# A change to a kernel

A Trainium2 kernel in raw Bass. Each change is traced through the code before it is run; then its result is given, and at the end why.

## The inputs

From the reference program:

~~~python
D_MODEL = 1024
BATCH = 1
SEQ = 512
DEPTH = 4
N_MIXERS = 3
N_HYENA = (DEPTH + 2) // 3
N_ATTN = (DEPTH + 1) // 3
N_POOL = DEPTH // 3
EPS = 1e-6
HY_ORDER = 2
HY_SHORT = 3
HY_EMB = 33
HY_BANDS = (HY_EMB - 1) // 2
HY_FW = 64
HY_INNER = 2
HY_TARGET = 1e-2
HY_FAST_PCT = 0.3
HY_SLOW_PCT = 1.5
HY_MIN_DECAY = math.log(HY_TARGET) / HY_SLOW_PCT
HY_MAX_DECAY = math.log(HY_TARGET) / HY_FAST_PCT
HEAD_DIM = 64
N_HEADS = D_MODEL // HEAD_DIM
N_KV = N_HEADS // 4
GROUP = N_HEADS // N_KV
WINDOW = 128
BLOCK = 128
REL_BUCKETS = 32
REL_MAX_DIST = 128
POOL_WINDOWS = (2, 4, 8, 16)
POOL_GROUP = D_MODEL // len(POOL_WINDOWS)
D_FF = -(-8 * D_MODEL // (3 * 256)) * 256
DEPTH_2 = 1
GRID_W = 64
CTX_LEN = 256
N_MOD = 6
GDN_HEADS = 8
GDN_DK = 128
GDN_DV = 128
GDN_CONV = 5
GDN_CHUNK = 64
DT_MIN = 0.001
DT_MAX = 0.1
GDN_QKV_W = GDN_HEADS * (2 * GDN_DK + GDN_DV)
MLA_HEADS = 8
MLA_Q_LORA = 384
MLA_KV_LORA = 256
MLA_NOPE = 128
MLA_ROPE = 64
MLA_V = 128
Q_BLOCK = 128
def setup_inputs(seed=0):
    out = dict(first_inputs(seed))
    for name, value in second_inputs(seed + 1).items():
        if name != "x":
            out[name + "_2"] = value
    return out
def setup_inputs(seed=0):
    import zlib
    import numpy as np
    out = dict(_drawn_inputs(seed))
    spreads = {}
    factors = {'norm_mix': 3.016,
     'hy_b_in': 4.097,
     'hy_conv_b': 3.91,
     'hy_f_b1': 4.809,
     'hy_f_bi': 2.696,
     'hy_f_freq': 8.0,
     'at_q_gain': 8.0,
     'at_k_gain': 8.0,
     'at_sink': 8.0,
     'pl_b': 4.071,
     'pl_scale': 4.428,
     'ctx_2': 5.533,
     'b_mod_2': 7.116,
     'norm_attn_2': 8.0,
     'norm_mlp_2': 26.87,
     'gdn_out_norm_2': 26.031,
     'mla_q_a_norm_2': 23.404,
     'mla_kv_a_norm_2': 30.733,
     'w_uq_2': 3.117,
     'q_norm_2': 24.578,
     'k_norm_2': 26.15}
    for name, (base, spread) in spreads.items():
        noise = np.random.default_rng([zlib.crc32(name.encode()), seed]).standard_normal(out[name].shape)
        drawn = base * np.exp(spread * noise) if base else spread * noise
        out[name] = jnp.asarray(drawn.astype(out[name].dtype))
    for name, factor in factors.items():
        out[name] = (out[name] * factor).astype(out[name].dtype)
    return out
~~~

## The kernel

This version passes the check below. Parts that the changes do not touch are left out, as marked.

~~~python
from contextlib import ExitStack
import math
import numpy as np
import concourse.bass as bass
from concourse import mybir
F32 = mybir.dt.float32
F32R = mybir.dt.float32r
ALU = mybir.AluOpType
ACT = mybir.ActivationFunctionType
AX_X = mybir.AxisListType.X
P = 128
T = 512
TC = 256
D = 1024
DT = D // P
# ... lines 16 to 24 left out
NB = T // P
HEADS, KVH, HD = 16, 4, 64
# ... lines 27 to 33 left out
MK = TC + T
# ... lines 35 to 42 left out
    at, out = 0, {}
# ... lines 44 to 72 left out
assert NTAB2 + 3 * 1024 + 256 + 192 + 64 <= NTAB
# ... lines 74 to 121 left out
def second_block_blocks():
    two = 2 * DT * P
    out = [("beta_decay", P, DT * 32)] + [("gdn_qk", P, two), ("gdn_vz", P, two)] * GH
    out += [("mla_down", P, two)] * 3 + ([("mla_up", P, 17 * P)] + [("mod", P, two)] * 2) * PAIRS
    out += [("mod", P, two)] * 8 + [("merge", P, two)] * 16 + [("w_out", P, two)] * 4
    return out + ([("mlp_in", P, two)] * 4 + [("mlp_out", P, DT * P)] * DT) * 4
# ... lines 128 to 130 left out
    at, out = 0, []
    for _, rows, cols in blocks:
# ... lines 133 to 148 left out
    at, out = 0, {}
# ... lines 150 to 158 left out
    def add(table, *names):
        for name in names:
            table[name] = len(table)
# ... lines 162 to 185 left out
MLA_UNITS = 32
def mla_mod_block(j):
    return 3 + 3 * (j // 2) + 1 + j % 2 if j < 8 else 7 + j
def mla_tiles():
    acc, aux = {}, {}
    def add(table, *names):
        for name in names:
            table[name] = len(table)
    add(aux, "rope_turn")
    for p in range(PAIRS):
        if p:
            add(aux, ("sums", p - 1))
        add(acc, *[("k", p, j) for j in range(4)])
        if p:
            add(aux, *[("rows", p - 1, j) for j in range(4)], ("turn", p - 1), ("mod", 2 * p - 2), ("mod", 2 * p - 1))
        else:
# ... lines 202 to 218 stand in the diff
    if gain[0] == "norm_ffn":
        return "ffn"
    return "attention" if gain[1] // DT % 3 else "hyena"
def run(handlers, schedule):
    for name, arg in schedule:
        handlers[name](arg)
def key_range(nb):
    return max(0, (nb - 1) * P), min(T, (nb + 2) * P)
def build_program(nc, stream, vecs, tabs, tabs2, x_in, ctx_in, first_mods, scratch, x_keep, diag, solved_t, solved_n, out, schedule):
# ... lines 228 to 230 left out
    with ExitStack() as stack:
# ... lines 232 to 249 left out
        tab = lines("tab", NTAB)
        ones = lines("ones", P)
        ident = lines("ident", P)
# ... lines 253 to 262 left out
        HOLD = DT * TC + DT * T + 8 * UNITS * GH
# ... lines 264 to 298 left out
        def carve(*sizes):
# ... lines 300 to 311 left out
            assert at <= WORK, (at, WORK)
# ... lines 313 to 319 left out
        fwd = {name: TB("fwd")[:, P * j:P * (j + 1)] for j, name in enumerate(FWD)}
# ... lines 321 to 329 left out
        acc_full = sem("acc_full")
# ... lines 331 to 408 left out
        max_set = sem("max_set")
        mprob_set = sem("mprob_set")
# ... lines 411 to 432 left out
        (qk, v_tm, PT, o_at, bias, sq_qk, root_qk, L, top, inv_sum) = carve(
            (12, T), (NB, 256), (2, 4, WIN), (DT, T), (HEADS, WIN), (2, T), (2, T), (2, 4, WIN), (8, 4), (2, 4, P))
        at_L2 = 12 * T + NB * 256 + 8 * WIN + DT * T + HEADS * WIN
# ... lines 436 to 440 left out
        (_, pb, cv, sq2, Em, A2, Tt, Tn, tm, kbufs, Sst, Rv, vn, vd, oacc, osq, Y6) = carve(
            (1, HOLD), (3, SPAN + 4), (3, SPAN), (2, SPAN), (2, 2, P), (2, UNITS, P), (UNITS, P), (UNITS, P), (2, UNITS, P),
            (2, SPAN), (2, 2, P), (2, P), (2, P), (2, P), (2, T), (1, T), (CH, 2 * SUB))
# ... lines 444 to 455 left out
        _, o_mla, kn, vm, qn = carve((1, HOLD), (DT, T), (8, MK), (CH, 8 * P), (8, T))
        cq = o_mla[:, 0:3, :]
        mla_scratch = o_mla.rearrange("p a b -> p (a b)")
        krot, q_sq = mla_scratch[:, 3 * T:3 * T + MK], o_mla[:, 5:8, :]
        PTm = work[:, 0:2 * MK].rearrange("p (a b c) -> p a b c", a=2, b=CH)
        k_sq = work[:, 0:2 * MK].rearrange("p (a b) -> p a b", a=2)
        vm_flat = vm.rearrange("p a b -> p (a b)")
        ckv_raw, ckv_sq, krsq = sq2, cv[:, 1:3, :], cv[:, 0, :]
        cq_sq = A2.rearrange("p a u i -> p (a u i)")[:, 0:3 * T].rearrange("p (a b) -> p a b", a=3)
        x_flat = x.rearrange("p a b -> p (a b)")
        qr, ropt = x[:, 0:4, :], x[:, 7, :]
        kr = [x_flat[:, 4 * T:4 * T + MK], x_flat[:, 4 * T + MK:4 * T + 2 * MK],
              gates.rearrange("p a b -> p (a b)")[:, 0:MK], kbuf2[:, 0:MK]]
        mla_tab = tab[:, NTAB2:NTAB]
        ckv = mla_tab[:, 0:2 * MK].rearrange("p (a b) -> p a b", a=2)
        Pm = mla_tab[:, 2 * MK:4 * MK].rearrange("p (a b) -> p a b", a=2)
        at = 4 * MK
        q_scale, q_scale_neg = mla_tab[:, at:at + 32], mla_tab[:, at + 32:at + 64]
        kr_mean, q_eps, ckv_col = mla_tab[:, at + 64:at + 70], mla_tab[:, at + 72:at + 76], mla_tab[:, at + 80:at + 86]
        norm_col = mla_tab[:, at + 88:at + 108]
        mtop = mla_tab[:, at + 112:at + 128].rearrange("p (a b) -> p a b", a=2)
        mod_col = [mla_tab[:, at + 128:at + 384], work[:, WORK - 256:WORK]]
        gsig, gpart = carve((2, T), (2, T))
        y_mix = [mla_tab[:, T * k:T * (k + 1)] for k in range(7)] + [gates.rearrange("p a b -> p (a b)")[:, 0:T]]
        SEQ, CTX = slice(TC + 4, SPAN), slice(0, TC)
        KSEQ, KCTX = slice(TC, MK), slice(0, TC)
        (_, pool_rows) = carve((1, 4 * DT * P + DT * T), (NB, D))
        def bank(t, aux=False):
            return banks[t % BANKS + (BANKS if aux else 0)]
# ... lines 485 to 490 left out
        def _(sp):
# ... lines 492 to 508 left out
                    n["acc"] += tiles
# ... lines 510 to 512 left out
                    n["acc"] += tiles
# ... lines 514 to 546 left out
            def attention(s):
                linear(6, 2)
                n["acc"] += NB
# ... lines 550 to 566 left out
            def gdn(_):
# ... lines 568 to 571 left out
                for t in range(LAST):
# ... lines 573 to 585 left out
                    for b in range(4):
                        bs = slice(SUB * b, SUB * (b + 1))
# ... lines 588 to 594 left out
                    for d in range(2):
                        rows = slice(32 * d, 32 * d + 24)
                        us = slice(CH * d, CH * (d + 1))
# ... lines 598 to 604 left out
                    for b in range(4):
                        bs = slice(SUB * b, SUB * (b + 1))
                        sp.dma_start(Tt[bs, :, bs], solved_t[:, b].rearrange("u j i -> j u i")).then_inc(blocks_in, 16)
                        sp.dma_start(Tn[bs, :, bs], solved_n[:, b].rearrange("u j i -> j u i")).then_inc(blocks_in, 16)
            def mla(_):
                for p in range(PAIRS):
                    load((acc_full, n["acc"] + MLA_ACC["v", p, CH - 1] + 1))
# ... lines 612 to 617 left out
                n["acc"] += len(MLA_ACC)
# ... lines 619 to 632 left out
        def _(pool):
            nc.gpsimd.memset(ones[:], 1.0)
            nc.gpsimd.memset(ident[:], 0.0).then_inc(consts_set, 1)
            pool.wait_ge(consts_set, 1)
            nc.gpsimd.affine_select(out=ident[:], in_=ident[:], compare_op=ALU.not_equal, fill=1.0, base=0,
# ... lines 638 to 765 left out
        def _(pe):
# ... lines 767 to 1022 left out
            def attention(s):
# ... lines 1024 to 1055 left out
                def scores(u):
                    nb, g = u // KVH, u % KVH
                    lo, hi = key_range(nb)
                    for hh in range(4):
                        h = 4 * g + hh
                        r = slice(64 * (h % 2), 64 * (h % 2) + 64)
                        b = open_acc()
                        mm(b[:, 0:hi - lo], qk[r, h // 2, nb * P:(nb + 1) * P], qk[r, 8 + g, lo:hi],
                           start=True, stop=True).then_inc(acc_full, 1)
# ... lines 1065 to 1076 left out
                def values(u):
                    nb, g = u // KVH, u % KVH
# ... lines 1079 to 1114 left out
            def pool_mixer(s):
                first, first_acc = n["xn"] - DT, acc.n
# ... lines 1117 to 1208 left out
            def gdn(_):
# ... lines 1210 to 1345 left out
                def sums(t):
# ... lines 1347 to 1350 left out
                    if h < GH:
                        pe.wait_ge(square_set, 2 * h + 2)
                        for j, (row, c) in enumerate([(0, c) for c in range(2, CH)] + [(1, c) for c in range(CH)]):
                            at = chunk_at(c)
                            ins = mm(b[:, j:j + 1], sq2[:, row, at:at + P], ones[:, 0:1], start=True, stop=True)
                    if 0 <= o < GH:
                        pe.wait_ge(osq_set, o + 1)
                        for j in range(NB):
                            ins = mm(b[:, 10 + j:11 + j], osq[:, 0, P * j:P * (j + 1)], ones[:, 0:1], start=True, stop=True)
                    ins.then_inc(a_full, 1)
                def rows(name, h, t, first, count_):
                    pe.wait_ge(col_set, t + 1)
                    b = a_tile(name, h)
                    for j in range(count_):
                        ins = mm(b[:, P * j:P * (j + 1)], ncol[:, first + j:first + j + 1].broadcast_to([P, P]), ident[:],
# ... lines 1366 to 1463 left out
            def mla(_):
                pe.wait_ge(head_set, GH)
                first_acc, first_aux = acc.n, aux.n
                half = TB2("half").rearrange("p (d i) -> p d i", d=2)
                parts = ((KSEQ, range(2, CH)), (KCTX, range(2)))
                def acc_tile(*name):
                    assert acc.n - first_acc == MLA_ACC[name], name
                    return open_acc()
                def aux_tile(name):
                    assert aux.n - first_aux == MLA_AUX[name], name
                    return open_aux()
                def acc_out(*name):
                    drained(acc, acc_drained, first_acc + MLA_ACC[name])
                def aux_out(*name):
                    drained(aux, aux_drained, first_aux + MLA_AUX[name])
                def column(b, at, pieces):
                    for j, (src, rhs) in enumerate(pieces):
                        ins = mm(b[:, at:at + 1], src, rhs, start=(j == 0), stop=(j == len(pieces) - 1))
                    return ins
                def chunk(c):
                    return slice(P * c, P * (c + 1))
                def rows(name, col, first, j):
                    b = aux_tile(name)
                    for c in parts[j][1]:
                        at = c - parts[j][1].start
                        ins = mm(b[:, P * at:P * (at + 1)], col[:, first + c:first + c + 1].broadcast_to([P, P]), ident[:],
                                 start=True, stop=True)
                    ins.then_inc(aux_full, 1)
                def k_proj(p, w):
                    if p == 0:
                        pe.wait_ge(ckv_ready, 1)
                    for i in range(2):
                        for j in range(2):
                            part = parts[j][0]
                            b = acc_tile("k", p, 2 * i + j)[:, 0:part.stop - part.start]
# ... lines 1499 to 1501 left out
                def q_proj(p, w):
                    for j in range(3):
                        b = acc_tile("q", p, j)
# ... lines 1505 to 1507 left out
                def v_proj(p, w):
                    wv = w[:, 13:17, :].rearrange("p w m -> p (w m)").rearrange("p (k m) -> p k m", k=2)
                    for c in range(CH):
                        b = acc_tile("v", p, c)
                        for k in range(2):
                            ins = mm(b[:, 0:2 * P], ckv[:, k, chunk(c)], wv[:, k, :], start=(k == 0), stop=(k == 1))
                        ins.then_inc(acc_full, 1)
                def sums(p):
                    pe.wait_ge(mla_sq, 9 + 7 * (p + 1))
                    b = aux_tile(("sums", p))
                    for i in range(2):
                        for c in range(4):
                            column(b, 4 * i + c, [(q_sq[:, i, chunk(c)], ones[:, 0:1]), (q_sq[:, 2, chunk(c)], half[:, i, 0:1])])
                    for i in range(2):
                        for c in range(CH):
                            ins = column(b, 8 + CH * i + c, [(k_sq[:, i, chunk(c)], ones[:, 0:1])])
# ... lines 1524 to 1526 left out
                    for i in range(2):
                        for j in range(2):
                            rows(("rows", p, 2 * i + j), norm_col, 8 + CH * i, j)
                def turn(p):
# ... lines 1531 to 1544 stand in the diff
                def turned(k):
                    pe.wait_ge(mprob_set, k + 1)
                    for j, cs in enumerate((range(4), range(4, CH))):
                        b = aux_tile(("t", k, j))
                        for c in cs:
                            at = c - cs.start
# ... lines 1551 to 1557 stand in the diff
                    for c in range(CH):
                        ins = mm(b[:, 0:P], vm[:, c, chunk(h)], PTm[:, k % 2, c, :], start=(c == 0), stop=(c == CH - 1))
                    ins.then_inc(aux_full, 1)
                pe.wait_ge(rope_in, 1)
                mm(aux_tile("rope_turn")[:], TB2("rope_turn"), krot[:, KSEQ], start=True, stop=True).then_inc(aux_full, 1)
                for p in range(PAIRS):
# ... lines 1564 to 1572 left out
                    else:
                        pe.wait_ge(mla_sq, 9 + 4)
                        b = aux_tile("cq_sums")
                        for c in range(4):
                            ins = column(b, c, [(cq_sq[:, k, chunk(c)], ones[:, 0:1]) for k in range(3)])
                        ins.then_inc(aux_full, 1)
                    q_proj(p, w)
                    v_proj(p, w)
                    blk.take()
# ... lines 1582 to 1594 stand in the diff
                        values(k - 1)
                    if k % 3 == 0 and 3 <= k <= 24:
                        blk.take()
                        mod(7 + k // 3)
                values(MLA_UNITS - 1)
# ... lines 1600 to 1628 left out
        def _(act):
# ... lines 1630 to 1633 left out
            def signal(ins, which):
                count[which.name] = count.get(which.name, 0) + 1
                ins.then_inc(which, 1)
                act.wait_ge(which, count[which.name])
            def drain(ins, t, in_aux=False):
                which = (aux_drained if in_aux else acc_drained)[t % BANKS]
                ins.then_inc(which, 1)
                act.wait_ge(which, t // BANKS + 1)
# ... lines 1642 to 1645 left out
            def full(tally, which):
                t = tally.take()
                act.wait_ge(which, t + 1)
                return t
# ... lines 1650 to 1668 left out
            def scaled(k, t, gain):
                act.wait_ge(acc_drained[acc.place(t)], acc.turn(t) + 1)
                signal(go(x_hi[:, k, :], x[:, k, :], ACT.Identity, scale=V(gain[0], gain[1] + k)), xhi_set)
            def norm(gain, then=None):
# ... lines 1673 to 1696 left out
                signal(go(rstd_col, rstd_col, ACT.Sqrt, bias=eps_col, scale=1.0 / D), root_set)
# ... lines 1698 to 1703 left out
                if then and not ffn_next:
                    for k in range(DT):
                        n["plain"] += 1
                        act.wait_ge(plain_set, n["plain"])
                        signal(go(x_hi[:, k, :], xn[:, k, :], ACT.Identity, bias=modv[:, 3 * DT + k, 0:1]), xhi_set)
# ... lines 1709 to 1735 left out
            def hyena(s):
                n["xn"] += DT
                small = VEC[f"hy_small{s}"][0]
                def sine_layer(j):
                    rows = P if j == 2 else 64
                    t = full(aux, aux_full)
                    drain(go(redu[0:rows, 0, :], bank(t, aux=True)[0:rows, :], ACT.Identity,
                             bias=freq_b[0:rows, 3 * s + j:3 * s + j + 1], scale=vec[0:rows, small + 256:small + 257]), t, True)
# ... lines 1744 to 1747 left out
                def shorts(j):
                    t = full(acc, acc_full)
# ... lines 1750 to 1752 left out
                    drain(go(pbuf[j % 2][:, 1:T + 1], bank(t)[:], ACT.Identity,
                       bias=V(f"hy_b_in{s}", j)), t)
# ... lines 1755 to 1757 left out
                def taps():
                    for pq in range(4):
                        for kind in range(2):
                            t = full(acc, acc_full)
                            drain(go(filt[:, kind, pq, :], bank(t)[:], ACT.Copy), t)
                def turned():
                    for r in range(4):
                        t = full(aux, aux_full)
# ... lines 1766 to 1836 left out
            def attention(s):
# ... lines 1838 to 1842 left out
                def root(t):
# ... lines 1844 to 1847 left out
                    signal(go(root_qk[:, t % 2, :], bank(a, aux=True)[:], ACT.Sqrt, bias=eps_col,
                       scale=1.0 / HD), root_set)
# ... lines 1850 to 1863 left out
                def exps(u):
                    nb, g = u // KVH, u % KVH
                    lo, hi = key_range(nb)
                    act.wait_ge(top_set, 2 * (u + 1))
                    for hh in range(4):
                        signal(go(L[u % 3][:, hh, 0:hi - lo], L[u % 3][:, hh, 0:hi - lo], ACT.Exp,
                           bias=top[:, 1, hh:hh + 1] if u % 2 == 0 else top[:, 5, hh:hh + 1],
                           accum_out=top[:, 2 + 4 * (u % 2), hh:hh + 1]), exp_set)
                    d = top[:, 3 + 4 * (u % 2), :]
                    signal(go(d, d, ACT.Exp), exp_set)
                def copies(u):
                    nb, g = u // KVH, u % KVH
                    lo, hi = key_range(nb)
                    for hh in range(4):
                        t = full(aux, aux_full)
                        drain(go(PT[:, u % 2, hh, 0:hi - lo], bank(t, aux=True)[:, 0:hi - lo], ACT.Copy), t, True)
                    if u:
                        aux.take()
# ... lines 1882 to 1892 left out
                for u in range(16):
                    if u < 15:
                        exps(u + 1)
                    copies(u)
# ... lines 1897 to 1910 left out
            def pool_mixer(s):
# ... lines 1912 to 1914 left out
                for m in range(DT):
                    t = full(acc, acc_full)
                    drain(go(pool_rows[:, m % NB, 512 * (m // NB):512 * (m // NB + 1)], bank(t)[:], ACT.Copy), t)
                    signal(go(x[:, m, :], x[:, m, :], ACT.Identity, bias=bs_col[:, m:m + 1]), biased)
# ... lines 1919 to 1921 left out
            def modulate(which):
                norm(None, ("mlp", 0) if which else None)
                n["xn"] += DT
                if which == 0:
# ... lines 1926 to 1928 left out
                    t = full(aux, aux_full)
                    act.wait_ge(xn_set, n["xn"])
                    signal(go(rstd[:, 0:TC], bank(t, aux=True)[:, 0:TC], ACT.Sqrt, bias=eps_col, scale=1.0 / D), root_set)
            def decays(_):
                t = full(aux, aux_full)
# ... lines 1934 to 1936 left out
                step(go(V("a_log", 0, 16), V("a_log", 0, 16), ACT.Exp))
                act.wait_ge(gate_set, 1)
                s_ = gates[:, 6, :]
                step(go(s_, s_, ACT.Exp))
                signal(go(s_, s_, ACT.Ln, bias=one_col), soft_set)
                t = full(aux, aux_full)
                act.wait_ge(aux_drained[aux.place(t)], aux.turn(t) + 1)
                for j in (3, 4, 5):
                    signal(go(gates[:, j, :], gates[:, j, :], ACT.Exp), soft_set)
# ... lines 1946 to 1952 left out
            def gdn(_):
# ... lines 1954 to 1960 left out
                def latent(t, slot):
# ... lines 1962 to 1974 left out
                    done(go(dst, b, ACT.Copy) if gain is None else go(dst, b, ACT.Identity, scale=gain), k, p_drained)
                def latent_root():
                    act.wait_ge(solved_out, 64 * GH)
                    k = take(P_AT, ("ckv_sums",), p_full)
                    signal(go(ckv_col, banks[P_BANKS[k % 2]][:, 0:CH], ACT.Sqrt, bias=eps_col, scale=1.0 / 256), ckv_root_set)
                def row_exp(h, c):
                    k = take(A_AT, ("kk", h, c), a_full)
                    b = banks[A_BANKS[k % 3]]
                    signal(go(er[:, c % 2], b[:, 2 * P:4 * P].rearrange("p (d i) -> p d i", d=2), ACT.Exp), erow_set)
                def diff_exp(h, c):
                    act.wait_ge(diff_set, CH * h + c + 1)
                    signal(go(Em[:, c % 2], Em[:, c % 2], ACT.Exp), ediff_set)
                for t in range(LAST):
# ... lines 1988 to 2004 left out
                    if 0 <= old < GH:
                        k = take(A_AT, ("low", old), a_full)
                        b = banks[A_BANKS[k % 3]]
                        done(go(Y5, b[:, 0:SUB * CH].rearrange("p (c i) -> p c i", c=CH), ACT.Copy, scale=-1.0), k, a_drained)
                        k = take(A_AT, ("flip", old), a_full)
                        b = banks[A_BANKS[k % 3]]
                        for q in range(4):
                            d, src = 1 - q % 2, q ^ 1
                            at, from_ = slice(SUB * q, SUB * (q + 1)), slice(SUB * src, SUB * (src + 1))
# ... lines 2014 to 2018 left out
                        done(go(Y6, b[:, 0:2 * SUB * CH].rearrange("p (c i) -> p c i", c=CH), ACT.Copy, scale=-1.0), k, a_drained)
# ... lines 2020 to 2038 left out
                    if new < GH or 0 <= out_ < GH:
                        k = take(A_AT, ("sums", t), a_full)
                        b = banks[A_BANKS[k % 3]]
                        if new < GH:
                            ins = go(ncol[:, 0:10], b[:, 0:10], ACT.Sqrt, bias=eps_col)
                            step(ins) if 0 <= out_ < GH else done(ins, k, a_drained)
                        if 0 <= out_ < GH:
                            done(go(ncol[:, 10:14], b[:, 10:14], ACT.Sqrt, bias=eps_col, scale=1.0 / P), k, a_drained)
# ... lines 2047 to 2059 left out
            def mla(_):
                first_acc, first_aux = acc.n, aux.n
                def squared(dst, sq, gain=None):
                    t = full(acc, acc_full)
                    b = bank(t)[:, 0:dst.shape[-1]]
                    signal(go(sq, b, ACT.Square), mla_sq)
                    drain(go(dst, b, ACT.Copy) if gain is None else go(dst, b, ACT.Identity, scale=gain), t)
                def norm_roots(p):
                    t = first_aux + MLA_AUX["sums", p]
                    act.wait_ge(aux_drained[t % BANKS], t // BANKS + 1)
                    signal(go(norm_col, norm_col, ACT.Sqrt), norm_root_set)
# ... lines 2071 to 2079 stand in the diff
                        act.wait_ge(aux_full, t + 1)
                        drain(go(PTm[:, k % 2, lo:hi, :].rearrange("p a b -> p (a b)"), bank(t, aux=True)[:, 0:P * (hi - lo)],
                                 ACT.Copy), t, True)
                act.wait_ge(head_set, GH)
                for p in range(PAIRS):
                    if p:
                        norm_roots(p - 1)
                    for i in range(2):
                        for part in (KSEQ, KCTX):
                            squared(kn[:, 2 * p + i, part], k_sq[:, i, part])
                    for i in range(2):
                        squared(qn[:, 2 * p + i, :], q_sq[:, i, :], V("q_norm", 0))
                    squared(qr[:, p, :], q_sq[:, 2, :], V("q_norm", 1))
                    for c in range(CH):
                        t = full(acc, acc_full)
# ... lines 2095 to 2110 stand in the diff
                    signal(go(g_hi[:, k, :], o_gdn[:, k, :], ACT.Copy), merge_hi_set)
                last = aux.n - 1
                act.wait_ge(aux_drained[aux.place(last)], aux.turn(last) + 1)
                for k in range(DT):
                    signal(go(m_hi[k], o_mla[:, k, :], ACT.Copy), merge_hi_set)
# ... lines 2116 to 2119 left out
            def merge(_):
                first = acc.n
                for m in range(DT):
                    for j in range(2):
# ... lines 2124 to 2127 left out
                        t = full(acc, acc_full)
# ... lines 2129 to 2133 left out
            def mlp(_):
                ends.clear()
                j = 0
                for part in range(4):
                    for f in range(DT):
# ... lines 2139 to 2143 left out
                        t = full(acc, acc_full)
# ... lines 2145 to 2161 left out
            t = full(aux, aux_full)
# ... lines 2163 to 2173 left out
        def _(dve):
            acc, aux, blk = Tally(BANKS), Tally(BANKS), Tally(RING)
            n = dict(sq=0, step=0, root=0, arg=0, exp=0, conv=0, xn=0, erow=0, ediff=0, sqm=0, xhi=0, mod=0, abs=0, pair=0, silu=0)
            tt_, ts_, stt = nc.vector.tensor_tensor, nc.vector.tensor_scalar, nc.vector.scalar_tensor_tensor
            count = {}
            def signal(ins, which):
                count[which.name] = count.get(which.name, 0) + 1
                ins.then_inc(which, 1)
                dve.wait_ge(which, count[which.name])
            def drain(ins, t, in_aux=False):
                which = (aux_drained if in_aux else acc_drained)[t % BANKS]
                ins.then_inc(which, 1)
                dve.wait_ge(which, t // BANKS + 1)
# ... lines 2187 to 2190 left out
            def full(tally, which):
                t = tally.take()
                dve.wait_ge(which, t + 1)
                return t
# ... lines 2195 to 2198 left out
            def scaled_low(k, gain):
                n["xhi"] += 1
                dve.wait_ge(xhi_set, n["xhi"])
                signal(stt(x_lo[:, k, :], x[:, k, :], V(gain[0], gain[1] + k), x_hi[:, k, :], ALU.mult, ALU.subtract), xn_set)
            def shifted_low(k, shift):
                n["xhi"] += 1
                dve.wait_ge(xhi_set, n["xhi"])
                signal(stt(x_lo[:, k, :], xn[:, k, :], modv[:, shift + k, 0:1], x_hi[:, k, :], ALU.add, ALU.subtract), xn_set)
# ... lines 2207 to 2210 left out
            def norm(gain):
# ... lines 2212 to 2223 left out
                for k in range(DT):
                    signal(stt(xn[:, k, :], x[:, k, :], V(gain[0], gain[1] + k), rows, ALU.mult, ALU.mult),
# ... lines 2226 to 2239 left out
            def rstd_rows():
                t = full(aux, aux_full)
                b = bank(t, True)
                step(nc.vector.tensor_copy(rstd_col, b[:, 0:NB]))
                ins = tt_(rstd_col, b[:, NB:2 * NB], rstd_col, ALU.add)
# ... lines 2245 to 2248 left out
                t = full(aux, aux_full)
# ... lines 2250 to 2254 left out
            def residual(bias_name=None, scale_name=None, fold_squares=True, layer=None):
                gain = ("norm_ffn", DT * layer) if layer is not None else None
                for m in range(DT):
                    if fold_squares and m >= 3:
                        fold(m - 2)
                    t = full(acc, acc_full)
                    if scale_name:
                        drain(stt(x[:, m, :], bank(t)[:], V(scale_name, m), x[:, m, :], ALU.mult, ALU.add), t)
                    elif bias_name:
                        drain(stt(x[:, m, :], bank(t)[:], V(bias_name, m), x[:, m, :], ALU.add, ALU.add), t)
# ... lines 2265 to 2272 left out
            def ffn(layer):
                for half in range(2):
                    for f in range(FT // 2):
                        gate = gate_tmp[:, f % 2, :]
                        t = full(acc, acc_full)
# ... lines 2278 to 2281 left out
                        t = full(acc, acc_full)
# ... lines 2283 to 2292 left out
            def hyena(s):
# ... lines 2294 to 2327 left out
                def gates(i, ct):
# ... lines 2329 to 2332 left out
                    drain(stt(z, y, invn[:, m:m + 1], gate, ALU.mult, ALU.mult), t, i == 3)
# ... lines 2334 to 2449 left out
            def attention(s):
                for j in range(12):
# ... lines 2452 to 2457 left out
                    drain(stt(qk[:, j, :], bank(t)[:], V("at_gain", 0 if j < 8 else 1), root_qk[:, j % 2, :],
                              ALU.mult, ALU.mult), t)
                acc.n += NB
                def logits(u):
                    nb, g = u // KVH, u % KVH
# ... lines 2463 to 2466 left out
                    for hh in range(4):
                        t = full(acc, acc_full)
                        drain(stt(L[u % 3][:, hh, 0:W], bank(t)[:, 0:W], HD ** -0.5, bias[:, 4 * g + hh, j0:j0 + W],
# ... lines 2470 to 2484 left out
                def outputs(u):
                    nb, g = u // KVH, u % KVH
                    t = first + (4 * (u + 2) + u if u < 15 else 79)
                    dve.wait_ge(aux_full, t + 1)
                    drain(nc.vector.tensor_copy(o_at[:, 2 * g:2 * g + 2, nb * P:(nb + 1) * P],
                                                bank(t, True)[:, 0:256].rearrange("p (a b) -> p a b", a=2)), t, True)
# ... lines 2491 to 2544 left out
            def modulate(which):
                shift, scale = (0, DT) if which == 0 else (3 * DT, 4 * DT)
# ... lines 2547 to 2612 left out
            def gdn(_):
# ... lines 2614 to 2671 left out
                def ks(h, s):
                    k = take(R_AT, ("ks", h, s), r_full)
                    b = banks[R_BANKS[k % 3]]
                    for d in range(2):
                        c = (s, back(s))[d]
                        ins = stt(Rv[:, d, :], b[:, d * P:(d + 1) * P], nege[:, d, c, h:h + 1], tm[:, h % 2, CH + c, :],
# ... lines 2678 to 2687 left out
                def sn(h, s):
                    k = take(R_AT, ("sn", h, s), r_full)
                    b = banks[R_BANKS[k % 3]]
                    for d in range(2):
                        c = (s, back(s))[d]
                        to, part = Sst[:, (s + 1) % 2, d, :], b[:, d * P:(d + 1) * P]
                        if s:
                            ins = stt(to, Sst[:, s % 2, d, :], egl[:, d, c, h:h + 1], part, ALU.mult, ALU.add)
# ... lines 2696 to 2708 left out
                def latent_columns():
                    for j in range(2):
                        out_of(P_AT, ("rope", j), p_drained)
                    step(ts_(krot[:, KCTX], krot[:, KCTX], V("k_norm", 1), None, ALU.mult))
                    signal(ts_(krot[:, KSEQ], krot[:, KSEQ], V("k_norm", 1), None, ALU.mult), rope_in)
# ... lines 2714 to 2716 left out
                    done(ts_(kr_mean, banks[P_BANKS[k % 2]][:, CH:2 * CH], 1.0 / 192, EPS, ALU.mult, ALU.add), k, p_drained)
                def latent_scaled(j):
# ... lines 2719 to 2721 left out
                    for k in range(2):
                        out_of(P_AT, ("ckv", k, j), p_drained)
                        ins = stt(ckv[:, k, part], ckv_raw[:, k, part], V("kv_a_norm", k), b, ALU.mult, ALU.mult)
                        step(ins) if k == 0 else done(ins, row, p_drained)
                dve.wait_ge(x_out, 16)
                for t in range(LAST):
# ... lines 2728 to 2788 left out
                    if lo < hi:
                        out_of(A_AT, ("sums", t), a_drained)
                        ins = nc.vector.reciprocal(ncol[:, lo:hi], ncol[:, lo:hi])
                        if new < GH:
                            step(ins)
                            ins = ts_(ncol[:, 0:4], ncol[:, 0:4], P ** -0.5, None, ALU.mult)
# ... lines 2795 to 2804 left out
                    if 0 <= out_ < GH:
                        k = take(A_AT, ("no", out_), a_full)
                        o = oacc[:, out_ % 2, :]
                        done(stt(o, o, V("gdn_norm"), banks[A_BANKS[k % 3]][:], ALU.mult, ALU.mult), k, a_drained)
# ... lines 2809 to 2814 left out
            def mla(_):
                first_acc, first_aux = acc.n, aux.n
                both = (KSEQ, KCTX)
                def acc_out(*name):
                    t = first_acc + MLA_ACC[name]
# ... lines 2820 to 2829 left out
                def norm_columns(p):
                    t, b = aux_in(("sums", p))
                    step(stt(norm_col[:, 0:8].rearrange("p (i c) -> p i c", i=2), b[:, 0:8].rearrange("p (i c) -> p i c", i=2),
                             1.0 / 192, q_eps.unsqueeze(1).broadcast_to([P, 2, 4]), ALU.mult, ALU.add))
                    drain(stt(norm_col[:, 8:20].rearrange("p (i c) -> p i c", i=2), b[:, 8:20].rearrange("p (i c) -> p i c", i=2),
# ... lines 2835 to 2837 left out
                    at = slice(8 * p, 8 * p + 8)
                    step(ts_(q_scale[:, at], norm_col[:, 0:8], 192 ** -0.5, None, ALU.mult))
                    step(ts_(q_scale_neg[:, at], norm_col[:, 0:8], -(192 ** -0.5), None, ALU.mult))
                def heads(p):
                    for i in range(2):
                        half_rows = slice(64 * i, 64 * i + 64)
                        for j, part in enumerate(both):
# ... lines 2845 to 2847 left out
                            k = kn[:, 2 * p + i, part]
                            step(stt(k, k, V("k_norm", 0), b, ALU.mult, ALU.mult))
                            drain(tt_(kr[p][half_rows, part], krot[half_rows, part], b[half_rows], ALU.mult), t, True)
                    signal(rotate(qr[:, p, :], ("turn", p)), heads_ready)
                def maxima(k):
                    m_ = mtop[:, k % 2, :]
                    for j, w_ in enumerate((T, TC)):
# ... lines 2855 to 2861 stand in the diff
                    acc_out("s", k, 1)
                    step(tt_(m_[:, 6:7], m_[:, 4:5], m_[:, 5:6], ALU.add))
# ... lines 2864 to 2870 stand in the diff
                step(rotate(krot[:, KSEQ], "rope_turn"))
                t, b = aux_in("cq_sums")
                drain(ts_(q_eps, b[:, 0:4], EPS / 384, EPS * EPS, ALU.mult, ALU.add), t, True)
                def mod_sums(j, js=range(DT)):
                    k = starts[("mla", 0)] + mla_mod_block(j)
                    dve.wait_ge(landed[k % RING], 16 * (k // RING + 1))
                    weigh(ring[:, k % RING, 0:2 * DT * P], mod_col[j % 2:j % 2 + 1], js)
                def mod_out(j):
                    t, _ = aux_in(("mod", j))
                    modulation(1, t)
                for p in range(PAIRS):
                    mod_sums(2 * p)
# ... lines 2883 to 2904 stand in the diff
                outputs(MLA_UNITS - 1)
                for k in range(DT):
                    merge_low(DT + k, g_lo[:, k, :], o_gdn[:, k, :], g_hi[:, k, :])
                acc.n = first_acc + len(MLA_ACC)
                aux.n = first_aux + len(MLA_AUX)
# ... lines 2910 to 2912 left out
            def merge(_):
                for m in range(DT):
                    for j in range(2):
# ... lines 2916 to 2920 left out
                        t = full(acc, acc_full)
# ... lines 2922 to 2925 left out
            def gated_residual(gate, fold_squares=False):
                for m in range(DT):
                    if fold_squares and m >= 3:
                        fold(m - 2)
                    t = full(acc, acc_full)
                    drain(stt(x[:, m, :], bank(t)[:], modv[:, gate + m, 0:1], x[:, m, :], ALU.mult, ALU.add), t)
# ... lines 2932 to 2945 left out
            for s in range(2):
                at = VEC[f"hy_small{s}"][0] + 256
                step(ts_(freq_b[:, 3 * s:3 * s + 3], vec[:, at + 1:at + 4], vec[:, at:at + 1], None, ALU.mult))
# ... lines 2949 to 2989 left out
    at = np.cumsum([0, 3 * D, D, 16, 16, 384, 256, 64, 2 * D])
# ... lines 2991 to 3014 left out
def shape_blocks():
# ... lines 3016 to 3022 left out
    for g, r in enumerate(POOL_R):
# ... lines 3024 to 3027 left out
        for j, q in enumerate((0, 1, NB - 1)):
# ... lines 3029 to 3035 left out
    for name, (at, n) in spec.items():
# ... lines 3037 to 3039 left out
def vec_parts(i):
# ... lines 3041 to 3052 left out
    two = lambda u: np.concatenate([u, u]).reshape(P, 1)
    v["at_gain"] = np.concatenate([two(i["at_q_gain"][0]), two(i["at_k_gain"][0])], axis=1)
# ... lines 3055 to 3062 left out
    for name in ("q_norm", "k_norm"):
        g = i[name + "_2"][0]
        v[name] = np.concatenate([g[:P].reshape(P, 1), two(g[P:])], axis=1)
# ... lines 3066 to 3125 left out
    for (name, rows, cols), at in zip(blocks, offsets):
# ... lines 3127 to 3141 left out
    ins = arrays_of(inputs)
# ... lines 3143 to 3152 left out
~~~

## The check

Each version is built for the chip and then run in the instruction-level simulator with its race detector on. The run must end, and the outputs must be finite and agree with the reference within bounds. A version can fail by a data race, a semaphore race, a deadlock, NaN or inf, wrong values, a read of memory that it has not written, or a refusal by the build. The simulator fills memory that was never written with NaN and refuses most reads of bytes that still belong to an earlier tile.

## Change 1, to the kernel above

~~~diff
--- before.py
+++ after.py
@@ -202,17 +202,22 @@
             add(aux, "cq_sums")
         add(acc, *[("q", p, j) for j in range(3)], *[("v", p, c) for c in range(CH)])
     add(aux, ("sums", PAIRS - 1))
-    add(acc, *[("s", k, part) for k in range(2) for part in range(2)])
+    add(acc, *[("s", k, part) for part in range(2) for k in range(2)])
     add(aux, *[("rows", PAIRS - 1, j) for j in range(4)], ("turn", PAIRS - 1), ("mod", 6), ("mod", 7))
     for k in range(MLA_UNITS):
-        if k + 2 < MLA_UNITS:
-            add(acc, ("s", k + 2, 0), ("s", k + 2, 1))
+        if k % 2 == 0 and k + 2 < MLA_UNITS:
+            add(acc, *[("s", k + 2 + i, part) for part in range(2) for i in range(2)])
         add(aux, ("t", k, 0), ("t", k, 1), *([("o", k - 1)] if k else []))
         if k % 3 == 0 and 3 <= k <= 24:
             add(aux, ("mod", 7 + k // 3))
     add(aux, ("o", MLA_UNITS - 1))
     return acc, aux
 MLA_ACC, MLA_AUX = mla_tiles()
+def mla_unit(k):
+    return 2 * (k // 8) + k % 2, k % 8 // 2
+def mla_scale(k):
+    h, nb = mla_unit(k)
+    return 4 * h + nb
 def split_target(gain):
     if gain is None or gain[0] == "norm_mix" and gain[1] // DT % 3 == 2:
         return None
@@ -1531,14 +1536,17 @@
                     acc_out("q", p, 2)
                     mm(aux_tile(("turn", p))[:], TB2("rope_turn"), qr[:, p, :], start=True, stop=True).then_inc(aux_full, 1)
                 def scores(k):
-                    h, nb = k // NB, k % NB
+                    h, nb = mla_unit(k)
                     pe.wait_ge(heads_ready, h // 2 + 1)
-                    half_rows, q = slice(64 * (h % 2), 64 * (h % 2) + 64), chunk(nb)
+                    q = chunk(nb)
                     for j in range(2):
                         part = parts[j][0]
-                        b = acc_tile("s", k, j)[:, 0:part.stop - part.start]
-                        mm(b, qn[:, h, q], kn[:, h, part], start=True, stop=False)
-                        mm(b, qr[half_rows, h // 2, q], kr[h // 2][half_rows, part], start=False, stop=True).then_inc(acc_full, 1)
+                        two = [acc_tile("s", k + i, j)[:, 0:part.stop - part.start] for i in range(2)]
+                        for i, b in enumerate(two):
+                            mm(b, qn[:, h + i, q], kn[:, h + i, part], start=True, stop=False)
+                        for i, b in enumerate(two):
+                            half_rows = slice(64 * i, 64 * i + 64)
+                            mm(b, qr[half_rows, h // 2, q], kr[h // 2][half_rows, part], start=False, stop=True).then_inc(acc_full, 1)
                 def mod(j):
                     assert aux.n - first_aux == MLA_AUX["mod", j]
                     mod_block(mod_col[j % 2:j % 2 + 1])
@@ -1551,7 +1559,7 @@
                             ins = nc.tensor.transpose(b[:, P * at:P * (at + 1)], Pm[:, k % 2, chunk(c)], ident[:])
                         ins.then_inc(aux_full, 1)
                 def values(k):
-                    h = k // NB
+                    h, _ = mla_unit(k)
                     b = aux_tile(("o", k))
                     aux_out("t", k, 0)
                     aux_out("t", k, 1)
@@ -1582,13 +1590,12 @@
                     blk.take()
                 sums(PAIRS - 1)
                 scores(0)
-                scores(1)
                 norm_rows(PAIRS - 1)
                 turn(PAIRS - 1)
                 for j in (2 * PAIRS - 2, 2 * PAIRS - 1):
                     mod(j)
                 for k in range(MLA_UNITS):
-                    if k + 2 < MLA_UNITS:
+                    if k % 2 == 0 and k + 2 < MLA_UNITS:
                         scores(k + 2)
                     turned(k)
                     if k:
@@ -2071,9 +2078,10 @@
                 def exps(k):
                     act.wait_ge(max_set, k + 1)
                     for j, part in enumerate((KSEQ, KCTX)):
-                        t = full(acc, acc_full)
+                        t = first_acc + MLA_ACC["s", k, j]
+                        act.wait_ge(acc_full, t + 1)
                         drain(go(Pm[:, k % 2, part], bank(t)[:, 0:part.stop - part.start], ACT.Exp, bias=mtop[:, k % 2, 3:4],
-                                 scale=q_scale[:, k:k + 1], accum_out=mtop[:, k % 2, 4 + j:5 + j]), t)
+                                 scale=q_scale[:, mla_scale(k):mla_scale(k) + 1], accum_out=mtop[:, k % 2, 4 + j:5 + j]), t)
                 def copies(k):
                     for j, (lo, hi) in enumerate(((0, 4), (4, CH))):
                         t = first_aux + MLA_AUX["t", k, j]
@@ -2095,16 +2103,19 @@
                         drain(go(vm[:, c, 2 * P * p:2 * P * (p + 1)], bank(t)[:, 0:2 * P], ACT.Copy), t)
                 norm_roots(PAIRS - 1)
                 exps(0)
-                for k in range(MLA_UNITS):
-                    if k + 1 < MLA_UNITS:
-                        exps(k + 1)
+                exps(1)
+                for k in range(0, MLA_UNITS, 2):
                     copies(k)
                     if k in (26, 28):
                         merge_weights((k - 26) // 2)
+                    if k + 2 < MLA_UNITS:
+                        exps(k + 2)
+                        exps(k + 3)
+                    copies(k + 1)
+                acc.n = first_acc + len(MLA_ACC)
                 for k in range(DT):
                     signal(go(x_hi_m[:, k, :], xn[:, k, :], ACT.Copy), merge_hi_set)
                 aux.n = first_aux + len(MLA_AUX)
-                assert acc.n == first_acc + len(MLA_ACC)
                 act.wait_ge(aux_full, aux.n)
                 act.dma_start(x[:], x_keep.rearrange("(k p) t -> p k t", p=P)).then_inc(x_back, 16)
                 for k in range(DT):
@@ -2855,7 +2866,7 @@
                         t = first_acc + MLA_ACC["s", k, j]
                         dve.wait_ge(acc_full, t + 1)
                         step(nc.vector.tensor_reduce(m_[:, j:j + 1], bank(t)[:, 0:w_], AX_X, ALU.max))
-                    signal(stt(m_[:, 3:4], m_[:, 0:1], m_[:, 1:2], q_scale_neg[:, k:k + 1], ALU.max, ALU.mult), max_set)
+                    signal(stt(m_[:, 3:4], m_[:, 0:1], m_[:, 1:2], q_scale_neg[:, mla_scale(k):mla_scale(k) + 1], ALU.max, ALU.mult), max_set)
                 def probs(k):
                     m_ = mtop[:, k % 2, :]
                     acc_out("s", k, 0)
@@ -2864,7 +2875,7 @@
                     step(nc.vector.reciprocal(m_[:, 6:7], m_[:, 6:7]))
                     signal(ts_(Pm[:, k % 2, :], Pm[:, k % 2, :], m_[:, 6:7], None, ALU.mult), mprob_set)
                 def outputs(k):
-                    h, nb = k // NB, k % NB
+                    h, nb = mla_unit(k)
                     t, b = aux_in(("o", k))
                     drain(nc.vector.tensor_copy(o_mla[:, h, P * nb:P * (nb + 1)], b[:, 0:P]), t, True)
                 signal(nc.vector.memset(mtop[:, 0, 7:8], 0.0), ckv_ready)
@@ -2883,22 +2894,27 @@
                     norm_columns(p)
                     if p == PAIRS - 1:
                         maxima(0)
+                        maxima(1)
                     mod_sums(2 * p + 1)
                     heads(p)
                     mod_out(2 * p)
                     mod_out(2 * p + 1)
-                for k in range(MLA_UNITS):
-                    if k + 1 < MLA_UNITS:
+                for k in range(0, MLA_UNITS, 2):
+                    if k:
+                        maxima(k)
                         maxima(k + 1)
-                    probs(k)
-                    if k > 1:
-                        outputs(k - 2)
-                    if k % 3 == 1 and 4 <= k <= 25:
-                        mod_out(7 + k // 3)
-                    if k % 3 == 1 and k < 24:
-                        mod_sums(8 + k // 3, range(4))
-                    if k % 3 == 2 and k < 24:
-                        mod_sums(8 + k // 3, range(4, DT))
+                    for i in range(2):
+                        if k > 2 or k and i:
+                            outputs(k - 3 + i)
+                        if (k - 2 + i) % 3 == 0 and 3 <= k - 2 + i <= 24:
+                            mod_out(7 + (k - 2 + i) // 3)
+                        probs(k + i)
+                    for u in (k, k + 1):
+                        if u % 3 == 1 and u < 24:
+                            mod_sums(8 + u // 3, range(4))
+                        if u % 3 == 2 and u < 24:
+                            mod_sums(8 + u // 3, range(4, DT))
+                outputs(MLA_UNITS - 3)
                 outputs(MLA_UNITS - 2)
                 for k in range(DT):
                     merge_low(k, xn_r[:, k, :], xn[:, k, :], x_hi_m[:, k, :])
~~~

### Trace

1. The diff, hunk by hunk.
 - `mla_tiles`: score tiles are listed in groups of four per pair of units, (k,0),(k+1,0),(k,1),(k+1,1). `mla_unit` and `mla_scale` are new.
 - PE `scores(k)`: works on two heads, touching four acc banks, `qn`, `kn`, `qr`, `kr`.
 - PE `values`: head index only.
 - PE main loop: `scores(k + 2)` only for even k; `scores(1)` goes.
 - ACT `exps`: explicit tile index and new `q_scale` column. ACT loop is now copies(k), exps(k+2), exps(k+3), copies(k+1); it touches `Pm`, `PTm`, `mtop`. `acc.n` is set by hand.
 - DVE `maxima` and `outputs`: index changes. DVE loop: two maxima, then outputs, mod_out and probs per unit, then mod_sums.

2. Index map. `mla_unit(k)` gives k=0 (0,0), k=1 (1,0), k=2 (0,1), k=7 (1,3), k=8 (2,0), k=31 (7,3). All 32 (head, block) pairs appear once. `scores(k)` is called with even k, so h is even and `h + i` is the head of unit k+i. `norm_columns(p)` fills `q_scale[:, 8 * p : 8 * p + 8]` in order i, c, which is column 4(2p+i)+c = 4h+nb, the value of `mla_scale`. `values` and `outputs` use the same map. Closed by these lines.

3. Score tiles. PE opens (k,0),(k+1,0) for j=0, then (k,1),(k+1,1) for j=1, which is the order of the new `add(acc, ...)`, so `assert acc.n - first_acc == MLA_ACC[name]` holds. Do the interleaved accumulation groups disturb each other? Each group has its own consecutive tile number, so its own bank through `banks[t % BANKS]`. The Trainium skill says `first_mm` clears only the bank it writes, and that matmuls of different row tiles may not share a bank; rows 0-63 and 64-127 go to different banks here. The `acc_full` increment sits on each group's second matmul, and matmuls complete in program order, so counts arrive in tile order. Closed.

4. Can the acc ring deadlock? The value of `BANKS` is not printed; 2·BANKS banks out of eight gives at most four. With four, `scores(2)` opens tiles over s(0,0), s(1,0), s(0,1), s(1,1), needing `exps(0)` and `exps(1)`. ACT runs both before its loop; they need `max_set` 1 and 2, given by `maxima(0)` and `maxima(1)` in DVE's last pair. `scores(0)` precedes PE's later rows work, so these maxima have their tiles. Middle trip: `scores(4)` at PE k=2 needs `exps(2)` and `exps(3)`; these need `maxima(2)` and `maxima(3)`, whose tiles came from `scores(2)` at PE k=0. No cycle.

5. Aux ring, with four banks. The order is t00,t01,t10,t11,o0,t20,t21,o1,t30,t31,o2,mod8,t40. Tile t30 reuses o0's bank, drained by `outputs(0)` at DVE k=2, i=1, before `probs(3)` permits `turned(3)`. mod8 is drained at k=4, i=1, where k-2+i=3, before `probs(5)` permits t50, which reuses it. `mod_sums(8)` is split over u=1 and u=2, both done by DVE k=2, ahead of PE's `mod(8)`, which follows `turned(3)` and `values(2)`. Last trips: `mod(15)` at PE k=24, `mod_out(15)` at DVE k=26, i=0. Outputs 27 and 28 fall at k=30, then 29, 30, 31 after the loop. No cycle shows.

6. `mtop` slots. `maxima(2)` rewrites columns 0, 1 and 3 of slot 0 after `probs(0)` waited for the drains of both `exps(0)` tiles. `exps(3)` writes columns 4 and 5 of slot 1 after `max_set` 4, which DVE signals after its `probs(1)`. Ordered.

7. `Pm` slot 0. `exps(2)` writes `Pm[:, 0]`, last read by `turned(0)`. ACT runs `copies(0)` first, whose `act.wait_ge(aux_full, t + 1)` for t(0,0) and t(0,1) proves those transposes complete. Closed by that wait.

8. `Pm` slot 1. `exps(3)` writes `Pm[:, k % 2, part]` with k%2=1. Its last readers are PE's transposes `Pm[:, k % 2, chunk(c)]` in `turned(1)`. Does anything put those before the write? The new order is `copies(k)`, `exps(k + 2)`, `exps(k + 3)`, `copies(k + 1)`: the wait that covers `turned(1)` is in `copies(1)`, after `exps(3)`.
 - ACT's own earlier waits reach only t(0,1), issued before `turned(1)`.
 - `exps(3)` waits `acc_full` for s(3,0) and s(3,1). PE issues these in `scores(2)` at k=0, before both `turned(0)` and `turned(1)`, so this gives no edge.
 - `exps(3)` waits `max_set` 4. DVE reaches it after `probs(1)` has signalled `mprob_set` 2, then `mod_sums(8, range(4))`, `maxima(2)` and `maxima(3)`. `mprob_set` only allows `turned(1)` to start; DVE does not wait for its end. The first `outputs` is at k=2, i=1, after those maxima.
 - `mod_sums` waits on `landed`, a block load. The ring's loading lines are partly left out, but PE only counts blocks in this phase, by `blk.take()` at k=3, 6, ..., 24, not after `turned(1)`.
 So the ACT write and PE read of `Pm[:, 1]` are unordered.

9. Does a later wait rescue the other trips? ACT k=2: `exps(5)` overwrites slot 1, read by `turned(3)`. Its scores come from `scores(4)`, issued before `turned(2)` and `turned(3)`. DVE before `maxima(5)` has waited only for o(0), which follows `turned(1)`. Late trip, ACT k=26: `exps(29)` against `turned(27)`. DVE before `maxima(29)` has waited for o(24) and `mod(15)`, both ahead of `turned(27)` on PE; no `mod_sums` remains there. `merge_weights` at 26 is left out, but every earlier trip lacks the edge too. In the old order, `exps(k + 1)` came after `copies(k - 1)`, which supplied it for both slots.

10. `PTm`. `copies(2)` rewrites slot 0 after `aux_full` of t(2,0). PE issues that after `values(0)`, and PE work completes in program order. Ordered. `vm` is not rewritten in the loop, and the diff adds no write to `kn` or `qn`. Closed.

11. Weighing. Indices, banks and both rings hold. One fault stands and recurs through the loop: ACT's Exp of unit k+3 writes the `Pm` half that PE's transposes of unit k+1 still read, with no semaphore path between them. The timing may favour PE, which would leave the values right, but the missing ordering is on the page for every schedule and a race detector looks for it. The forecast is a data race on `Pm`, first at `exps(3)` against `turned(1)`.

Verdict before the run: it fails with a data race (chance of passing: 6 in 100).

### Result

The version failed with a data race.

~~~text
RaceCondition: Single-core race (core 0)
WRITE(tab) without proper synchronization with prior op READ(tab) which is PE instruction #12456, but this WRITE is only synchronized with PE instructions through #12453.
Prior Instruction I-17493 :  PE Matmult out=[dt.float32@bank4_set+256:[[512, 128], [1, 128]]] in=[dt.float32@ident_set:[[128, 128], [1, 128]], dt.float32@tab_set+4224:[[5248, 128], [1, 128]]] start_tensor_calc=True stop_tensor_calc=True is_transpose=True tile_size=(128, 128) tile_position=(0, 0) 
Current Instruction I-24896 : ACT Activation wait:S[acc_full]>=554 out=[dt.float32@tab_set+4224:[[5248, 128], [1, 512]], dt.float32@tab_set+4860:[[5248, 128], [1, 1]]] in=[dt.float32@bank1_set:[[512, 128], [1, 512]], dt.float32@tab_set+4859:[[5248, 128], [1, 1]], dt.float32@tab_set+4741:[[5248, 128], [1, 1]], 0] func=ActivationFunctionType.Exp  update:S[acc_drained1]++1
~~~

## Trying a fix

Step 8 found this fault. The READ of `tab_set+4224` by PE #12456 is a `turned` transpose of `Pm` slot 1. The WRITE is the Exp of a second unit, `exps(k + 3)`, synchronised only through #12453. The repair must put it behind the `aux_full` wait in `copies(k + 1)`.

~~~diff
--- before.py
+++ after.py
@@ -2111,6 +2111,7 @@
                     if k + 2 < MLA_UNITS:
                         exps(k + 2)
+                    copies(k + 1)
+                    if k + 2 < MLA_UNITS:
                         exps(k + 3)
-                    copies(k + 1)
                 acc.n = first_acc + len(MLA_ACC)
                 for k in range(DT):
~~~

`copies(k + 1)` waits for both transpose tiles of `turned(k + 1)` before `exps(k + 3)` overwrites that slot. No cycle forms: those transposes need `probs(k + 1)`, which needs only the earlier `exps(k + 1)`, and `scores(k + 4)` comes after them on PE. Ring counts are unchanged. The remaining risk is `merge_weights` at 26, whose left-out body may overwrite data that the paired head order still reads. Chance of passing: 86 in 100.

The patched version passed the check.

The run confirms that `copies(k + 1)` ahead of `exps(k + 3)` cures the race without a reported deadlock; the patched version was not run on a chip. It gives up the Exp of unit k+3 overlapping unit k+1's transposes; the pairing stays. "Must" is too strong: another wait on those tiles would serve. "Needs only the earlier `exps(k + 1)`" is false: DVE also runs `outputs(k - 2)` before `probs(k + 1)`. The `merge_weights` risk guessed at left-out lines.

## Why change 1 failed

The rule comes from the message: a write must be ordered after the earlier read of the same bytes. Before the change, `copies(k - 1)` preceded `exps(k + 1)` in ACT's order, and its `aux_full` wait protected the slot.

On a chip the hazard is real: the Trainium skill's architecture page says the engines run in parallel and unsynchronised access to one memory is a hazard. Whether values would go wrong depends on timing (not run).

The trace in hindsight. Step 8 decided it and holds, naming the pair in the message. Its reach is supported too: ACT is synchronised only through the PE instruction three before the read, so likely just ahead of the first transpose of `turned(1)`. The message also fits the four banks that step 4 took without a printed `BANKS`: 553 mod 4 is 1, bank1 and `acc_drained1`. Step 8 left the ring's loading lines open; for `exps(3)` the message shows that no edge came from there. The later trips in step 9 follow from the code but were not reported. The patched version passed, so no second fault showed behind the first, and the finding of no cycle in steps 4 and 5 was not contradicted under the new ACT order.

To carry over. When a loop over reused slots is reordered, find for each slot's next write what orders it after the last reader: a wait, direct or through other engines, an explicit drain between two accesses of one engine, or one engine's own order where that is enough. The signal that releases the reader shows only that the reader may start.
